# Two-layer modulated network: convolution-retention mixer, S5 mixer, MLPs

A Trainium2 kernel in Tile, and a series of changes to it. Each change is traced through the code, then its result is given.

The kernel keeps the residual as eight [128, 512] tiles in `xp` and runs a convolution and retention mixer, an MLP, an S5 mixer and a second MLP, each scaled and gated by columns of `mod` and `gs` computed from c. Most weight blocks are loaded through the `raw` pool and split into a rounded high part and a remainder, and `mm3` accumulates three products per block in PSUM tiles of the eight-slot pool `pp`. Generators in `self.bg` and `self.bg2` weave vector work and modulation blocks between the matrix products; `step` paces the first, and calls of `bg2` advance the second. The S5 matrices are built in SBUF, stored to DRAM tiles and read back in `s5`. Tile orders producers and consumers through slots and tracked accesses, and `keep_in_program_order` fixes the order of the sync loads and of pinned instructions.

## The inputs

The reference program's inputs, by name, type and shape:

~~~text
x: float32 [1, 512, 1024]
c: float32 [1, 1024]
norm_g: float32 [2, 2, 1024]
ada_w: float32 [2, 1024, 6144]
ada_b: float32 [2, 6144]
w_in: float32 [1, 1024, 3072]
conv_w: float32 [1, 31, 512]
conv_b: float32 [1, 512]
cln_g: float32 [1, 512]
cln_b: float32 [1, 512]
w_out: float32 [1, 1024, 1024]
s5_lam_re: float32 [1, 2, 64, 64]
s5_lam_im: float32 [1, 2, 64, 64]
s5_log_step: float32 [1, 2, 64]
s5_b_re: float32 [1, 2, 64, 64, 16]
s5_b_im: float32 [1, 2, 64, 64, 16]
s5_c_re: float32 [1, 2, 64, 16, 64]
s5_c_im: float32 [1, 2, 64, 16, 64]
s5_d: float32 [1, 1024]
w_glu_a: float32 [1, 1024, 1024]
w_glu_b: float32 [1, 1024, 1024]
w_fc1: float32 [2, 1024, 4096]
w_fc2: float32 [2, 4096, 1024]
norm_f: float32 [1024]
~~~

## The kernel

This version passes the check below. Parts that the changes do not touch are left out, as marked.

~~~python
import math
import numpy as np
import concourse.bacc as bacc
import concourse.bass as bass
import concourse.tile as tile
from concourse import mybir
from contextlib import ExitStack
from concourse.bass_utils import run_bass_kernel_spmd as _run
F32 = mybir.dt.float32
F32R = mybir.dt.float32r
I32 = mybir.dt.int32
AF = mybir.ActivationFunctionType
ALU = mybir.AluOpType
MUL, ADD, SUB = ALU.mult, ALU.add, ALU.subtract
P = 128
S = 512
D = 1024
NT = D // P
FF = 4096
HEADS = 4
TAPS = 31
G = 64
L = 8
NK = S // L
EPS = 1e-6
ADT = ((0, 12), (0, 13), (0, 14), (0, 15), (1, 18), (1, 19), (1, 12), (1, 13), (1, 14), (1, 15), (1, 20), (1, 21))
def _units(w):
    k, m = w.shape
    v = w.reshape(k // 1024, 8, P, m // P, P)
    return np.ascontiguousarray(v.transpose(3, 0, 2, 1, 4)).reshape(m // P, k // 1024, P, 1024)
def _consts():
    half = 64
    inv = 10000.0 ** (-np.arange(0, P, 2, dtype=np.float64) / P)
    ang = np.arange(S, dtype=np.float64)[None, :] * inv[:, None]
    rope = np.empty((P, 2, S), np.float32)
    rope[:half, 0] = rope[half:, 0] = np.cos(ang)
    rope[:half, 1] = -np.sin(ang)
    rope[half:, 1] = np.sin(ang)
    gam = 1.0 - 2.0 ** (-5.0 - np.arange(HEADS, dtype=np.float64))
    dist = np.abs(np.arange(896)[None, :] - 384 - np.arange(P)[:, None]).astype(np.float64)
# ... lines 41 to 49 left out
def _layout(i):
    f = {k: np.asarray(v) for k, v in i.items()}
    o = {}
    o["x"] = f["x"].reshape(S, NT, P).transpose(1, 2, 0)
    o["cT"] = f["c"].reshape(NT, P).T
    o["ng"] = f["norm_g"].reshape(4, NT, P).transpose(2, 0, 1).reshape(P, 4 * NT)
    o["nf"] = f["norm_f"].reshape(NT, P).T
    o["adn"] = f["ada_w"].reshape(2, 2, 4, P, 24, 256).transpose(0, 4, 1, 3, 2, 5).reshape(2, 24, 2, P, 1024)
    adt = [f["ada_w"][l][:, 256 * n:256 * n + 256].T.reshape(2, P, 1024) for l, n in ADT]
    o["adt"] = np.stack(adt)
    o["c_row"] = f["c"].reshape(1, 1024)
    o["adab"] = f["ada_b"].reshape(96, P).T
    w = f["w_in"][0]
    o["w_av"] = _units(w[:, 0:1024])
    o["w_qk"] = _units(w[:, 1024:2048])
    o["w_v"] = w[:, 2048:2560].reshape(4, 2, P, 512).transpose(0, 2, 1, 3).reshape(4, P, 1024)
    o["w_g"] = _units(w[:, 2560:3072])
    cw = f["conv_w"][0].reshape(TAPS, 4, P).transpose(2, 1, 0)
    o["cvw"] = cw.reshape(P, 4 * TAPS)
    o["cvp"] = np.concatenate([f[n][0].reshape(4, P).T for n in ("conv_b", "cln_g", "cln_b")], axis=1)
    o["w_out"] = _units(f["w_out"][0])
    o["w_ga"] = _units(f["w_glu_a"][0])
# ... lines 72 to 75 left out
    for n in ("lam_re", "lam_im"):
        o[n] = f["s5_" + n][0].transpose(0, 2, 1).reshape(P, G)
    o["lstep"] = np.repeat(f["s5_log_step"][0][:, None, :], 64, axis=1).reshape(P, G)
    bc = [f["s5_" + n][0].transpose(0, 3, 1, 2) for n in ("c_re", "c_im")]
    bc += [f["s5_" + n][0].transpose(0, 2, 1, 3) for n in ("b_re", "b_im")]
    o["bc"] = np.stack(bc, axis=2).reshape(P, 4, 8, 128).transpose(2, 0, 1, 3)
    bt = np.stack([f["s5_" + n][0].transpose(3, 1, 0, 2).reshape(16, 16, 512) for n in ("b_re", "b_im")], axis=2)
    o["bt"] = np.tile(bt.transpose(1, 0, 2, 3), (1, 8, 1, 1))
    dsk = np.zeros((16, G, 16), np.float32)
    dsk[np.arange(16), :, np.arange(16)] = f["s5_d"][0].reshape(G, 16).T
    o["dsk"] = dsk.reshape(16, 8, P).transpose(1, 0, 2)
    o.update(_consts())
    return {k: np.ascontiguousarray(v) for k, v in o.items()}
def _fit(fn, lo, hi, deg):
    x = np.cos(np.pi * (np.arange(400) + 0.5) / 400) * (hi - lo) / 2 + (hi + lo) / 2
    return np.polynomial.Chebyshev.fit(x, fn(x), deg, domain=[lo, hi]).convert(
        kind=np.polynomial.Polynomial).coef
class Stream:
    def __init__(self, kern, srcs, loads=3, splits=2):
        self.kern, self.srcs, self.loads, self.splits = kern, list(srcs), loads, splits
        self.raws, self.units = [], []
    def ahead(self, loads, splits):
        k = self.kern
        while self.srcs and len(self.raws) + len(self.units) < loads:
            self.raws.append(k.load_unit(self.srcs.pop(0)))
        while self.raws and len(self.units) < splits:
            self.units.append(k.split_unit(self.raws.pop(0)))
    def __next__(self):
        self.ahead(self.loads + 1, self.splits + 1)
        return self.units.pop(0)
class Kern:
    def __init__(self, tc, a):
        self.tc, self.nc, self.a = tc, tc.nc, a
        self.bg = []
        self.debt = 0.0
        self.fill = []
        self.pin = False
        self.stack = ExitStack()
    def step(self, us):
        self.debt += us
        while self.debt > 0 and self.bg:
            try:
                c = next(self.bg[0])
                self.debt -= c
                self.spent = getattr(self, 'spent', 0) + c
            except StopIteration:
                self.bg.pop(0)
        if not self.bg:
            self.debt = 0.0
    def drain(self, until=None):
        while self.bg and (until is None or until in self.bg):
            self.step(1.0)
    def psum(self):
        return self.pp.tile([P, 512], F32, name="ps", tag="ps")
    def work(self, shape=(P, 512), dt=F32):
        return self.wk.tile(list(shape), dt, name="wk", tag="wk")
    def mm(self, out, lhsT, rhs, start=True, stop=True, **kw):
        i = self.nc.tensor.matmul(out, lhsT=lhsT, rhs=rhs, start=start, stop=stop, **kw)
        if self.pin:
            self.tc.keep_in_program_order(i)
        return i
    def load(self, out, src):
        self.tc.keep_in_program_order(self.nc.sync.dma_start(out, src))
    def load_unit(self, src):
        raw = self.raw.tile([P, 1024], F32, name="raw", tag="raw")
        self.load(raw, src)
        return raw
    def split_unit(self, raw):
        nc = self.nc
        hi = self.wh.tile([P, 1024], F32R, name="wh", tag="wh")
        lo = self.wl.tile([P, 1024], F32R, name="wl", tag="wl")
        nc.scalar.copy(hi, raw)
        nc.vector.tensor_tensor(lo, raw, hi.bitcast(F32), SUB)
        return hi, lo, raw
    def unit(self, src):
        return self.split_unit(self.load_unit(src))
    def mm3(self, ps, w, k, x, first, last):
        hi, lo = w[0][:, k * P:(k + 1) * P], w[1][:, k * P:(k + 1) * P]
        self.mm(ps, hi, x[0], first, False)
        self.mm(ps, hi, x[1], False, False)
        self.mm(ps, lo, x[0], False, last)
    def gemm(self, src, count, xs, done, group=1, pace=0.0):
        gs = group if isinstance(group, (list, tuple)) else [group]
        m = gi = 0
        while m < count:
            g = min(gs[min(gi, len(gs) - 1)], count - m)
            gi += 1
            ws = [next(src) for _ in range(g)]
            pss = [self.psum() for _ in range(g)]
            ks = range(8)
            for n, k in enumerate(ks):
                for w, ps in zip(ws, pss):
                    self.mm3(ps, w, k, xs[k], n == 0, n == len(ks) - 1)
            for j, ps in enumerate(pss):
                done(m + j, ps)
                self.step(pace)
            m += g
    def split(self, src, dst=None, tag=("hh", "hl")):
        nc = self.nc
        hi = self.hp.tile([P, 512], F32R, name=tag[0], tag=tag[0])
        lo = self.hp.tile([P, 512], F32R, name=tag[1], tag=tag[1])
        nc.scalar.copy(hi, src)
        nc.vector.tensor_tensor(lo, src, hi.bitcast(F32), SUB)
        return hi, lo
    def col_sums(self, ps, col, tiles):
        for b in range(4):
            for n, t in enumerate(tiles):
                self.mm(ps[:, col + b:col + b + 1], t[:, b * P:(b + 1) * P], self.one,
                        n == 0, n == len(tiles) - 1)
    def rsqrt(self, ps, n, scale):
        nc = self.nc
        v = self.sm.tile([P, 16], F32, name="rv", tag="rv")[:, :n]
        r = self.sm.tile([P, 16], F32, name="rr", tag="rr")[:, :n]
        t = self.sm.tile([P, 16], F32, name="rt", tag="rt")[:, :n]
# ... lines 190 to 197 left out
    def bcast(self, ps, v):
        for b in range(4):
            self.mm(ps[:, b * P:(b + 1) * P], v[:, b:b + 1].broadcast_to([P, P]), self.ident)
    def add_sq(self, i, t, last=False):
        nc = self.nc
        if i == 0:
            self.ssq = self.acc.tile([P, 512], F32, name="ssq", tag="ssq")
            self.sqs = [self.ssq]
            nc.scalar.activation(self.ssq, t, AF.Square)
        else:
            sq = self.work()
            nc.scalar.activation(sq, t, AF.Square)
            if last:
                self.sqs.append(sq)
            else:
                nc.vector.tensor_tensor(self.ssq, self.ssq, sq, ADD)
# ... lines 214 to 232 left out
    def ada_ends(self):
        for d in self.ends:
            self.ada_end(*d)
    def norm_tiles(self, tiles, pb, gs, sh):
        nc, pin = self.nc, self.tc.keep_in_program_order
        hs = []
        def end():
            t, i, hi, lo = hs[-1]
            pin(nc.vector.scalar_tensor_tensor(lo, t, sh[:, i:i + 1], hi.bitcast(F32), ADD, SUB))
            hs[-1] = hi, lo
        for n, i in enumerate(tiles):
# ... lines 244 to 247 left out
            hi = self.hp.tile([P, 512], F32R, name="hh", tag="hh")
            lo = self.hp.tile([P, 512], F32R, name="hl", tag="hl")
# ... lines 250 to 253 left out
    def ada_load(self, l, n):
        return [self.load_unit(self.a["adn"][l, n, h]) for h in range(2)]
    def ada_mm(self, blk):
        l, n, raws = blk
        return l, n, *self.vecmat(self.cT, [lambda k: raws[k // 4][:, k % 4 * 256:(k % 4 + 1) * 256]])
    def vecmat(self, v, w):
        ps = self.psum()
        n = 256 // len(w)
        for c, part in enumerate(w):
            for h in range(2):
                for g in range(4):
                    k = 4 * h + g
                    self.mm(ps[32 * g:32 * g + 32, c * n:(c + 1) * n], v[:, k:k + 1].broadcast_to([P, 32]),
                            part(k), h == 0, h == 1, tile_position=(0, 32 * g))
        row = self.sm.tile([P, 256], F32, name="adr", tag="adr", bufs=3)
        self.nc.scalar.copy(row, ps[:, 0:256])
        return ps, row
    def vecmat_end(self, ps, row):
        for j in range(2):
            self.mm(ps[:, j:j + 1], row[:, j * P:(j + 1) * P], self.sel)
    def ada_end(self, l, n, ps, row):
        self.vecmat_end(ps, row)
        self.ada_out(l, n, ps[:, 0:2])
    def ada_out(self, l, n, v):
        nc = self.nc
        q = l * 48 + 2 * n
        i = nc.vector.tensor_tensor(self.mod[:, q:q + 2], v, self.adab[:, q:q + 2], ADD)
        if self.pin:
            self.tc.keep_in_program_order(i)
        w, c = n // 4, 2 * (n % 4)
        if w in (1, 4):
            c += (2 * l + (w == 4)) * NT
            nc.vector.scalar_tensor_tensor(self.gs[:, c:c + 2], self.mod[:, q:q + 2], 1.0,
                                           self.ng[:, c:c + 2], ADD, MUL)
    def ada(self, blk):
        self.ada_end(*self.ada_mm(blk))
    def ada_bg(self, l, ns):
        for n in ns:
            blk = (l, n, self.ada_load(l, n))
            yield 0.0
            self.ada(blk)
            yield 0.2
    def ada_dve(self, l, pool):
        nc = self.nc
        cb, sc = pool.tile([P, 1024], F32, name="cb"), pool.tile([P, 1024], F32, name="sc")
        self.load(cb, self.a["c_row"].broadcast_to([P, 1024]))
        nc.scalar.activation(sc, cb, AF.Sigmoid)
        nc.vector.tensor_tensor(cb, cb, sc, MUL)
        for b, (_, n) in enumerate(ADT):
            if ADT[b][0] != l:
                continue
            raws = [self.load_unit(self.a["adt"][b, h]) for h in range(2)]
            yield 0.2
            v = self.sm.tile([P, 16], F32, name="rv", tag="rv")[:, 0:2]
            for h, raw in enumerate(raws):
                nc.vector.scalar_tensor_tensor(raw, raw, 1.0, cb, MUL, MUL, accum_out=v[:, h:h + 1])
            self.ada_out(l, n, v)
    def ada_fill(self, l, n):
        self.fill = [(l, n + i, self.ada_load(l, n + i)) for i in range(2)]
    def modc(self, l, w):
        return self.mod[:, l * 48 + w * 8:l * 48 + w * 8 + 8]
    def gsc(self, l, w):
        return self.gs[:, (2 * l + w) * NT:(2 * l + w + 1) * NT]
    def mixer0(self):
        nc, tc, a = self.nc, self.tc, self.a
        with ExitStack() as st:
            mx = st.enter_context(tc.tile_pool(name="mx", bufs=1))
            cvw = mx.tile([P, 4 * TAPS], F32, name="cvw")
            cvp = mx.tile([P, 12], F32, name="cvp")
# ... lines 323 to 327 left out
            def ld(n):
                return [(0, n, self.ada_load(0, n)), (0, n + 4, self.ada_load(0, n + 4))]
            def units(us, k):
                for w, ps in us:
                    self.mm3(ps, w, k, hs[k], k == 0, k == 7)
            hs, us, cur = [], [], ld(0)
            with tc.tile_pool(name="first", bufs=4) as first:
                raws = []
                for s in order[:4]:
                    raw = first.tile([P, 1024], F32, name="rw", tag="rw")
# ... lines 338 to 340 left out
                pb = self.rstd()
                def tiles(n, cur):
                    for c in cur:
                        self.ada_end(*c)
                    hs.extend(self.norm_tiles((2 * n, 2 * n + 1), pb, self.gsc(0, 0), self.modc(0, 0)))
# ... lines 346 to 362 left out
            mx2 = st.enter_context(tc.tile_pool(name="mx2", bufs=1))
            rope = mx2.tile([P, 2, S], F32, name="rope")
            acc = [None] * 4
            sig = {}
            def conv(i, ap):
                ac = mx.tile([P, S], F32, name=f"cacc{i}", tag=f"cacc{i}")
                acc[i] = ac
                nc.scalar.activation(ac, ap[:, 0:S], AF.Identity, bias=cvp[:, i:i + 1],
                                     scale=cvw[:, i * TAPS:i * TAPS + 1])
                for t in range(1, TAPS):
                    nc.vector.scalar_tensor_tensor(ac, ap[:, t:t + S], cvw[:, i * TAPS + t:i * TAPS + t + 1],
                                                   ac, MUL, ADD)
                    yield 0.66
            def av_done(m, ps):
                i = m // 2
                if m % 2 == 0:
                    sg = self.work()
                    nc.scalar.activation(sg, ps, AF.Sigmoid)
                    sig[i] = sg
                    return
                ap = mx.tile([P, S + 30], F32, name="apad", tag="apad", bufs=2)
                nc.gpsimd.memset(ap[:, 0:15], 0.0)
                nc.gpsimd.memset(ap[:, S + 15:S + 30], 0.0)
                nc.vector.tensor_tensor(ap[:, 15:S + 15], ps, sig[i], MUL)
                self.bg.append(conv(i, ap))
            self.bg2 = self.ada_bg(0, [8, 9, 10, 11, 16, 17, 18, 19, 20, 21])
            def bg2():
                next(self.bg2, None)
            for m, ps in enumerate(pss):
                av_done(m, ps)
            src = Stream(self, order[4:] + [a["w_qk"][i, 0] for i in range(8)] + [a["w_v"][u] for u in range(4)] +
                         [a["w_g"][m, 0] for m in range(4)] + [a["w_out"][m, 0] for m in range(8)])
            self.gemm(src, 4, hs, lambda m, ps: (av_done(m + 4, ps), bg2()), pace=3.2)
            self.load(rope, a["k_rope"])
            qk = {}
            def rope_done(which):
                def f(m, ps):
                    t1 = self.work()
                    t2 = self.work()
                    sw = self.work()
                    nc.scalar.copy(sw[0:64], ps[64:128])
                    nc.scalar.copy(sw[64:128], ps[0:64])
                    nc.vector.tensor_tensor(t1, ps, rope[:, 0, :], MUL)
                    nc.vector.tensor_tensor(t2, sw, rope[:, 1, :], MUL)
                    r = mx2.tile([P, S], F32, name=f"{which}{m}", tag=f"{which}{m}")
                    nc.vector.tensor_tensor(r, t1, t2, ADD)
                    qk[which, m] = r
                    bg2()
                return f
            self.gemm(src, 4, hs, rope_done("q"), pace=2.6)
# ... lines 413 to 427 left out
            for t in range(4):
                v = mx2.tile([P, S], F32, name=f"v{t}", tag=f"v{t}")
# ... lines 430 to 432 left out
            def g_done(m, ps):
                sg = self.work()
                nc.scalar.activation(sg, ps, AF.Sigmoid)
                g = mx2.tile([P, S], F32, name=f"g{m}", tag=f"g{m}")
                nc.vector.tensor_tensor(g, ps, sg, MUL)
                gt[m] = g
            def load_dec(h):
                dec = mx2.tile([P, 896], F32, name="dec", tag="dec", bufs=3)
                self.load(dec, a["k_dec"][:, h, :])
                return dec
# ... lines 443 to 446 left out
            def scores(h):
# ... lines 448 to 451 left out
                for j in range(4):
                    ps = self.psum()
                    self.mm(ps, qk["k", h][:, j * P:(j + 1) * P], qk["q", h])
                    t = mx2.tile([P, S], F32, name="pm", tag="pm", bufs=6)
                    nc.vector.tensor_tensor(t, ps, dec[:, (3 - j) * P:(3 - j) * P + S], MUL)
                    pm[h].append(t)
            def values(h):
                rp = self.psum()
                for j in range(4):
                    self.mm(rp, vt[j][:, h * P:(h + 1) * P], pm[h][j], j == 0, j == 3)
                sq = self.work()
                nc.scalar.activation(sq, rp, AF.Square)
                nc.vector.tensor_tensor(gt[h], rp, gt[h], MUL)
                self.col_sums(stat, 4 * h, [sq])
            def gate_unit(m):
                self.gemm(src, 1, hs, lambda _, ps: g_done(m, ps), pace=2.0)
            as_ = []
            def ln_mean():
                pm_ = self.psum()
                for i in range(4):
                    self.mm(pm_, self.mean.broadcast_to([P, P]), acc[i], i == 0, i == 3)
                sqs = []
                for i in range(4):
                    nc.vector.tensor_tensor(acc[i], acc[i], pm_, SUB)
                    self.add_sq(i, acc[i])
            def ln_rstd():
                ps = self.psum()
                self.col_sums(ps, 0, [self.ssq])
                return self.rsqrt(ps, 4, 1.0 / 512)
# ... lines 481 to 490 left out
            for h in range(HEADS):
# ... lines 492 to 502 left out
                self.step(2.0)
                bg2()
            ws = [next(src) for _ in range(4)]
            pss = [self.psum() for _ in ws]
            def out_units(ks, xs):
                for k in ks:
                    for w, ps in zip(ws, pss):
                        self.mm3(ps, w, k, xs[k], k == 0, k == 7)
            out_units(range(4), as_)
            r = self.rsqrt(stat, 16, 1.0 / P)
            rs = []
            for h in range(HEADS):
                pb = self.psum()
                self.bcast(pb, r[:, 4 * h:4 * h + 4])
                nc.vector.tensor_tensor(gt[h], gt[h], pb, MUL)
                rs.append(self.split(gt[h]))
            out_units(range(4, 8), as_ + rs)
            st.close()
            self.open_fp()
            gate = self.modc(0, 2)
            for _ in self.bg2:
                pass
            dp = ExitStack()
            dve = self.ada_dve(0, dp.enter_context(tc.tile_pool(name="cb", bufs=1, reuse_waits="tile")))
            def o_done(m, ps):
                xn = self.xp.tile([P, S], F32, name="x", tag="x")
                nc.vector.scalar_tensor_tensor(
                    xn.rearrange("p (j k) -> p k j", j=L), ps.rearrange("p (k j) -> p k j", j=L),
                    gate[:, m:m + 1], self.x[m].rearrange("p (k j) -> p k j", j=L), MUL, ADD)
                self.x[m] = xn
                self.add_sq(m, xn, m == 7)
                self.pre(0, m)
                next(dve, None)
                if m == 4:
                    for _ in dve:
                        pass
                    self.ada_fill(0, 22)
            for m, ps in enumerate(pss):
                o_done(m, ps)
            del ws
            self.gemm(src, 4, as_ + rs, lambda m, ps: o_done(m + 4, ps))
            dp.close()
    def open_fp(self):
        self.fp = self.stack.enter_context(
            self.tc.tile_pool(name="fp", bufs=8, side="right", reuse_waits="tile"))
    def pre(self, l, i):
        nc = self.nc
        if i == 0:
            self.xg = []
        g = self.gsc(l, 1)[:, i:i + 1]
        hi = self.fp.tile([P, 512], F32R, name="fh", tag="fh")
        lo = self.fp.tile([P, 512], F32R, name="fl", tag="fl")
        nc.scalar.activation(hi, self.x[i], AF.Identity, scale=g)
        nc.vector.scalar_tensor_tensor(lo, self.x[i], g, hi.bitcast(F32), MUL, SUB)
        self.xg.append((hi, lo))
    def mlp(self, l, pace=0.0, each=lambda n: None):
        nc, a = self.nc, self.a
        src = []
        for q in range(4):
            src += [a[f"fc1_{l}"][q * 8 + m, 0] for m in range(8)] + [a[f"fc2_{l}"][m, q] for m in range(8)]
        src = Stream(self, src, 1, 1)
        gate, shift = self.modc(l, 5), self.modc(l, 3)
        ws = [next(src) for _ in range(2)]
        pss = [self.psum() for _ in ws]
        def ahead(*ks):
            def f():
                for k in ks:
                    for w, ps in zip(ws, pss):
                        self.mm3(ps, w, k, self.xg[k], k == 0, k == 7)
            return f
        vm = []
        def shifts():
            vm.extend(self.vecmat(shift, [lambda k, w=w: w[2][:, k * P:(k + 1) * P] for w in ws]))
# ... lines 576 to 582 left out
        cm = self.sm.tile([P, 2], F32, name="cm", tag="cm", bufs=1)
# ... lines 584 to 586 left out
        for q in range(4):
            fs = []
            def f_done(m, ps, c=None):
# ... lines 590 to 597 left out
                hi = self.fp.tile([P, 512], F32R, name="fh", tag="fh")
                lo = self.fp.tile([P, 512], F32R, name="fl", tag="fl")
# ... lines 600 to 610 left out
            def o_done(m, ps):
                nc.vector.scalar_tensor_tensor(self.x[m], ps, gate[:, m:m + 1], self.x[m], MUL, ADD)
                if q == 3:
                    self.add_sq(m, self.x[m], m == 7)
                each(16 * q + 8 + m)
                if q == 3 and m == 5 and l == 0:
                    self.ada_fill(1, 10)
            self.gemm(src, 8, fs, o_done, pace=pace)
    def ops(self):
        V = self.nc.vector
        cost = [0.0]
        def charge(o):
            n = 1
            for d in o.shape[1:]:
                n *= d
            cost[0] += 0.07 + n / 960.0
        def take():
            c, cost[0] = cost[0], 0.0
            return c
        def tt(o, x, y, op=MUL):
            V.tensor_tensor(o, x, y, op)
            charge(o)
        def ts(o, x, s1, s2=None, op0=MUL, op1=None):
            V.tensor_scalar(o, x, s1, s2, op0, op1 if op1 is not None else (ADD if s2 is not None else ALU.bypass))
            charge(o)
        def stt(o, x, s, y, op0, op1):
            V.scalar_tensor_tensor(o, x, s, y, op0, op1)
            charge(o)
        def cp(o, x):
            V.tensor_copy(o, x)
            charge(o)
        def cmul(orr, oi, ar, ai, br, bi, t1, t2):
            tt(t1, ar, br)
            tt(t2, ai, bi)
            tt(orr, t1, t2, SUB)
            tt(t1, ar, bi)
            tt(t2, ai, br)
            tt(oi, t1, t2, ADD)
        return tt, ts, stt, cp, cmul, take
    def s5_powers(self, w1, w2, fr, fi, wo):
        nc, tc, a = self.nc, self.tc, self.a
        V = nc.vector
        tt, ts, stt, cp, cmul, take = self.ops()
        cnt = [0]
        def small():
            cnt[0] += 1
            return pa.tile([P, G], F32, name=f"s{cnt[0]}", tag=f"s{cnt[0]}")
        def wide():
            return pa.tile([P, 512], F32, name="wd", tag="wd", bufs=4)
        with tc.tile_pool(name="pa", bufs=1, reuse_waits="tile") as pa:
            t1, t2, t3, t4, t5 = (small() for _ in range(5))
            lr, li, dt, ph = small(), small(), small(), small()
            sgn = pa.tile([P, 1], F32, name="sgn")
            ki = pa.tile([P, G], I32, name="ki")
# ... lines 665 to 670 left out
            MAGIC = 12582912.0
# ... lines 672 to 735 left out
            pr = pa.tile([P, 9, G], F32, name="pr")
            pi = pa.tile([P, 9, G], F32, name="pi")
# ... lines 738 to 770 left out
            def unit(r, i):
                tt(t1, r, r)
                tt(t2, i, i)
                tt(t1, t1, t2, ADD)
                ts(t1, t1, -0.5, 1.5, MUL, ADD)
                tt(r, r, t1)
                tt(i, i, t1)
            def square(r, i):
                tt(t1, r, r)
                tt(t2, i, i)
                stt(i, i, 2.0, r, MUL, MUL)
                tt(r, t1, t2, SUB)
# ... lines 783 to 793 left out
            lo_r = pa.tile([P, G, 8], F32, name="lor")
            lo_i = pa.tile([P, G, 8], F32, name="loi")
            up_r = pa.tile([P, G, 8], F32, name="upr")
            up_i = pa.tile([P, G, 8], F32, name="upi")
            q1g = w1.rearrange("p (g m) -> p g m", m=8)
            q2g = w2.rearrange("p (g m) -> p g m", m=8)
            for rr, ii in ((lo_r, lo_i), (up_r, up_i)):
                nc.gpsimd.memset(rr[:, :, 0], 1.0)
                nc.gpsimd.memset(ii[:, :, 0], 0.0)
                for n in (1, 2, 4):
                    br = er.rearrange("p (g o) -> p g o", o=1).broadcast_to([P, G, n])
                    bi = ei.rearrange("p (g o) -> p g o", o=1).broadcast_to([P, G, n])
                    cmul(rr[:, :, n:2 * n], ii[:, :, n:2 * n], rr[:, :, 0:n], ii[:, :, 0:n], br, bi,
                         q1g[:, :, 0:n], q2g[:, :, 0:n])
# ... lines 808 to 810 left out
                yield take()
            fpr, fpi = (wide().rearrange("p (m g) -> p m g", m=8) for _ in range(2))
            br = gr.rearrange("p (o g) -> p o g", o=1).broadcast_to([P, 8, G])
            bi = gi.rearrange("p (o g) -> p o g", o=1).broadcast_to([P, 8, G])
            cmul(fpr, fpi, pr[:, 1:9], pi[:, 1:9], br, bi, q1, q2)
            yield take()
            win = []
            for src, t in ((pr, wo[0]), (pi, wo[1])):
                cp(t[0:64], src[0:64, 0:8].rearrange("p m g -> p g m"))
                cp(t[64:128], src[64:128, 0:8].rearrange("p m g -> p g m")[:, :, ::-1])
                yield take()
            for src in (fpr, fpi):
                t = wide().rearrange("p (g m) -> p g m", m=8)
                cp(t[0:64], src[0:64].rearrange("p m g -> p g m")[:, :, ::-1])
                cp(t[64:128], src[64:128].rearrange("p m g -> p g m"))
                win.append(t)
                yield take()
            for r in range(2):
                pst = self.psum()
                for b in range(4):
                    nc.tensor.transpose(pst[:, b * P:(b + 1) * P],
                                        win[r].rearrange("p g m -> p (g m)")[:, b * P:(b + 1) * P], self.ident)
                w = (w1, w2)[r]
                nc.scalar.copy(w, pst)
                for b in range(4):
                    nc.gpsimd.dma_start(self.d_pw[r, :, b * 16:(b + 1) * 16, :].rearrange("j g q -> g j q"),
                                      w[:, b * P:(b + 1) * P])
                yield 0.0
            B = 8
            for b in range(G // B):
                gsl = slice(b * B, (b + 1) * B)
                tb = [wide(), wide()]
                v4 = lambda t: t.rearrange("p (g u l) -> p g u l", g=B, u=8)
                ur = up_r[:, gsl].rearrange("p g (u o) -> p g u o", o=1).broadcast_to([P, B, 8, 8])
                ui = up_i[:, gsl].rearrange("p g (u o) -> p g u o", o=1).broadcast_to([P, B, 8, 8])
                lr_ = lo_r[:, gsl].rearrange("p g (o l) -> p g o l", o=1).broadcast_to([P, B, 8, 8])
                li_ = lo_i[:, gsl].rearrange("p g (o l) -> p g o l", o=1).broadcast_to([P, B, 8, 8])
                cmul(v4(tb[0]), v4(tb[1]), ur, ui, lr_, li_, v4(w1), v4(w2))
                for r in range(2):
                    nc.gpsimd.dma_start(self.d_tab[b, :, r], tb[r])
                yield take()
    def s5_matrices(self, pl):
        nc, tc, a = self.nc, self.tc, self.a
        tt, ts, stt, cp, cmul, take = self.ops()
        def put(o, i):
            tc.keep_in_program_order(nc.gpsimd.dma_start(o, i))
        w1 = pl.tile([P, 512], F32, name="w1")
        w2 = pl.tile([P, 512], F32, name="w2")
        fri = pl.tile([P, 2, G], F32, name="fri")
        wori = pl.tile([P, 2, G, 8], F32, name="wori")
        fr, fi = fri[:, 0], fri[:, 1]
        wo = [wori[:, 0], wori[:, 1]]
        yield from self.s5_powers(w1, w2, fr, fi, wo)
        B = 8
        with tc.tile_pool(name="pb", bufs=1, reuse_waits="tile") as pb_:
            def tl(n, shape, bufs=2):
                return pb_.tile([P] + shape, F32, name=n, tag=n, bufs=bufs)
            def load(h):
                gh = slice(h * 4, h * 4 + 4)
                pb = tl("pb", [2, 512])
                bt = tl("bt", [2, 512])
                for r in range(2):
                    put(pb[:, r, :], self.d_pw[r:r + 1, :, gh, :].rearrange(
                        "o j g q -> j o (g q)").broadcast_to([8, 16, 512]))
                put(bt, a["bt"][h])
                return pb, bt
            def load_bc(b):
                bc = tl("bc", [4, B, 16])
                dk = pb_.tile([16, B, 16], F32, name="dk", tag="dk", bufs=2)
                put(bc.rearrange("p r g c -> p r (g c)"), a["bc"][b])
                put(dk.rearrange("p g c -> p (g c)"), a["dsk"][b])
                return bc, dk
# ... lines 883 to 886 left out
                def join():
                    put(self.d_kk[:, gq, 0:112], kr[1, :, :, 0:112])
                    put(self.d_kk[:, gq, 112:240], kr[0])
                def row(j):
                    return lambda: put(dt_[j], self.d_kk[:, gq, (7 - j) * 16:(7 - j) * 16 + P])
                return [lambda: None, lambda: None, join, lambda: None] + [row(j) for j in range(L)]
            def next_late():
                if late:
                    late.pop(0)()
# ... lines 896 to 975 left out
    def s5(self):
        nc, tc, a = self.nc, self.tc, self.a
        B = 8
        N = B * 66
        tiles = dict(bufs=1, reuse_waits="tile")
        def pin(i):
            return tc.keep_in_program_order(i)
        def tt(*args):
            pin(nc.vector.tensor_tensor(*args))
        with tc.tile_pool(name="s5", **tiles) as sp:
            mats = {}
            def load(b, *names):
                if b > 7:
                    return
                gsl = slice(b * B, (b + 1) * B)
                for n in names:
                    shape, src = {"wi": ([P, B, 2, P], self.d_wi[:, gsl]), "cs": ([P, 2, B * NK], self.d_tab[b]),
                                  "tt": ([P, B, P], self.d_t[:, gsl]), "e": ([P, B, 2, P], self.d_e[:, gsl])}[n]
                    t = sp.tile(shape, F32, name=n, tag=n, bufs=2)
                    self.load(t, src)
                    mats[n, b] = t
# ... lines 997 to 1000 left out
            U = 4
# ... lines 1002 to 1004 left out
            sr = sp.tile([P, 2, B, 66], F32, name="sr")
            nc.vector.memset(sr[:, :, :, 0:66:65], 0.0)
            dcys = []
            for n in range(2):
                d = sp.tile([P, B, 66], F32, name=f"dcy{n}")
# ... lines 1010 to 1012 left out
            def decays(b):
                d = dcys[b % 2]
                m = self.m8[:, b * B:(b + 1) * B].rearrange("p (g o) -> p g o", o=1)
                pin(nc.scalar.copy(d[0:64, :, 1:66], m[0:64].broadcast_to([64, B, 65])))
                pin(nc.scalar.copy(d[64:128, :, 0:65], m[64:128].broadcast_to([64, B, 65])))
            def turn(out, src):
                n = src.shape[0]
                i = nc.tensor.transpose(out, src, self.ident[0:n, 0:n])
                if self.pin:
                    pin(i)
            hs, us, mid_u = [], [], {}
            def turn_u(i):
# ... lines 1025 to 1027 left out
                t = sp.tile([64, B, 4, 2, 16], F32, name="tu", tag="tu")
# ... lines 1029 to 1031 left out
            def turn_u2(i):
                t = mid_u.pop(i)
                ps = self.psum()
                for g in range(B):
                    turn(ps[:, g * NK:(g + 1) * NK], t[:, g])
                u = self.hp.tile([P, B, NK], F32, name="hl", tag="hl")
                pin(nc.scalar.copy(u, ps.rearrange("p (g k) -> p g k", g=B)))
                us.append(u)
# ... lines 1040 to 1049 left out
            def scan(b, sps, mid):
# ... lines 1051 to 1059 left out
                for r in range(2):
                    xt = sp.tile([P, 2 + N], F32, name="xt", tag=f"xt{r}", bufs=1)
# ... lines 1062 to 1068 left out
                for r in range(2):
# ... lines 1070 to 1072 left out
                    o = sp.tile([P, B, NK], F32, name="hx", tag=f"hx{r}", bufs=1)
# ... lines 1074 to 1077 left out
            def outputs(b, hx):
# ... lines 1079 to 1086 left out
                zy = sp.tile([64, L, 2, 4, 16], F32, name="zy", tag="zy")
# ... lines 1088 to 1092 left out
            def turn_z(b):
                zy = yt.pop(b)
                ps = self.psum()
                for i in range(L):
                    turn(ps[:, i * NK:(i + 1) * NK], zy[:, i])
                hi = self.hp.tile([P, 512], F32R, name="hh", tag="hh")
                pin(nc.scalar.copy(hi, ps))
                zs.append((hi, ps))
            def low(b):
                hi, ps = zs[b]
                lo = self.hp.tile([P, 512], F32R, name="hl", tag="hl")
                tt(lo, ps, hi.bitcast(F32), SUB)
                zs[b] = (hi, lo)
            gate = self.modc(1, 2)
            keep = {}
            def done(n, ps):
                m = n // 2
                if n % 2 == 0:
                    sg = self.work()
                    nc.scalar.activation(sg, ps, AF.Sigmoid)
                    keep[m] = sg
                    return
                t = self.work()
                nc.vector.tensor_tensor(t, ps, keep.pop(m), MUL)
                nc.vector.scalar_tensor_tensor(self.x[m], t, gate[:, m:m + 1], self.x[m], MUL, ADD)
                self.add_sq(m, self.x[m], m == 7)
                if pres is None:
                    self.pre(1, m)
                else:
                    pres.append(m)
            pss, pres = [], []
            def glu(b, ws, pss):
                for w, ps in zip(ws, pss):
                    self.mm3(ps, w, b, zs[b], b == 0, b == 7)
            decays(0)
            pb = self.rstd()
            ws = [self.split_unit(r) for r in raws]
            for i in range(8):
                t = self.work()
                nc.vector.scalar_tensor_tensor(t, self.x[i], self.gsc(1, 0)[:, i:i + 1], pb, MUL, MUL)
                h = self.hp.tile([P, 512], F32, name="hh", tag="hh")
                nc.scalar.activation(h, t, AF.Identity, bias=self.modc(1, 0)[:, i:i + 1])
                hs.append(h)
                if i < 2:
                    turn_u(i)
                    turn_u2(i)
                if i == 0:
                    sps = inputs(0)
                    nc.scalar.activation(self.work()[:, 0:1], us[0][:, 0, 0:1], AF.Gelu_apprx_tanh)
                if i == 1:
                    self.ada_ends()
            load(1, "cs")
            self.pin = True
            load(2, "wi")
            load(1, "tt", "e")
            for b in range(8):
# ... lines 1149 to 1153 left out
                if b == 7:
                    adas = [self.ada_mm(blk) for blk in adas]
                    w2 = []
                    for r, tag in zip(raws, ("wi", "wi", "e")):
                        t = sp.tile([P, B, 2, P], F32R, name="w2", tag=tag, bufs=2).rearrange("p g r c -> p (g r c)")
# ... lines 1159 to 1161 left out
                if b + 1 < 8:
                    decays(b + 1)
                    sps = inputs(b + 1)
                load(b + 3, "wi")
                load(b + 2, "cs")
                if b >= 1:
                    load(b + 1, "tt", "e")
                if b + 2 < 8:
                    turn_u2(b + 2)
                if b == 4:
                    raws = [self.load_unit(s) for s in srcs[U:U + 3]]
                if b == 5:
                    adas = [(1, n, self.ada_load(1, n)) for n in (16, 17)]
                if b >= 1:
                    if not pss:
                        pss = [self.psum() for _ in ws]
                    glu(b - 1, ws, pss)
                outputs(b, hx)
            for r, w in zip(raws, w2):
                tt(w[1], r, w[0].bitcast(F32), SUB)
            for m in adas:
                self.ada_end(*m)
            src = Stream(self, srcs[U + len(w2):])
            src.ahead(3, 0)
            p2 = [self.psum(), self.psum()]
            for k in range(3):
                glu(k, w2, p2)
            turn_z(7)
            for k in range(3, 5):
                glu(k, w2, p2)
            low(7)
            glu(7, ws, pss)
            self.pin = False
            for n, ps in enumerate(pss):
                done(n, ps)
            src.ahead(3, 3)
            p2.append(self.psum())
            for k in range(5, 8):
                glu(k, w2[:2], p2)
            for n in range(2):
                done(n + U, p2[n])
            for k in range(8):
                glu(k, w2[2:], p2[2:])
            done(U + 2, p2[2])
        self.open_fp()
        for i in pres:
            self.pre(1, i)
        pres = None
        with tc.tile_pool(name="cb", **tiles) as cbp:
            self.bg.append(self.ada_dve(1, cbp))
            self.gemm(src, 14 - k, zs, lambda n, ps: done(n + k, ps), pace=0.25)
            self.drain()
            self.ada_fill(1, 22)
            self.gemm(src, 2, zs, lambda n, ps: done(n + 14, ps))
    def run(self, out):
        nc, tc, a = self.nc, self.tc, self.a
        PS, DR = bass.MemoryType.PSUM, bass.MemoryType.DRAM
        with tc.tile_pool(name="cst", bufs=1) as cst, \
                tc.tile_pool(name="xp", bufs=10) as self.xp, \
                tc.tile_pool(name="hp", bufs=8) as self.hp, \
                tc.tile_pool(name="raw", bufs=7) as self.raw, \
                tc.tile_pool(name="wh", bufs=4) as self.wh, \
                tc.tile_pool(name="wl", bufs=4) as self.wl, \
                tc.tile_pool(name="wk", bufs=8) as self.wk, \
                tc.tile_pool(name="acc", bufs=1) as self.acc, \
                tc.tile_pool(name="sm", bufs=2) as self.sm, \
                tc.tile_pool(name="dr", bufs=1, space=DR) as dr, \
                tc.tile_pool(name="pp", bufs=8, space=PS) as self.pp:
            def ct(name, shape):
                return cst.tile(shape, F32, name=name)
# ... lines 1232 to 1245 left out
            for i in range(8):
                x = self.xp.tile([P, S], F32, name="x", tag="x")
# ... lines 1248 to 1260 left out
            self.d_tab = dr.tile([8, P, 2, 512], F32, name="d_tab")
            self.d_pw = dr.tile([2, 8, G, P], F32, name="d_pw")
            self.d_e = dr.tile([P, G, 2, P], F32, name="d_e")
            self.d_wi = dr.tile([P, G, 2, P], F32, name="d_wi")
            self.d_kr = dr.tile([16, P, P], F32, name="d_kr")
            self.d_t = dr.tile([P, G, P], F32, name="d_t")
            self.d_kk = dr.tile([16, G, 240], F32, name="d_kk")
            self.mixer0()
            with tc.tile_pool(name="pl", bufs=1, reuse_waits="tile") as pl:
# ... lines 1270 to 1287 left out
def build(body, arrays, out_shape, out_name="out"):
    nc = bacc.Bacc("TRN2", target_bir_lowering=False, num_devices=1)
    args = {n: nc.dram_tensor(n, v.shape, mybir.dt.from_np(v.dtype), kind="ExternalInput").ap()
            for n, v in arrays.items()}
    out = nc.dram_tensor(out_name, out_shape, F32, kind="ExternalOutput").ap()
# ... lines 1293 to 1296 left out
def kernel(**inputs):
    arrays = _layout(inputs)
    o = build(lambda tc, a, out: Kern(tc, a).run(out), arrays, (NT, P, S))
    o = o.reshape(D, L, NK).transpose(2, 1, 0).reshape(1, S, D)
    return np.ascontiguousarray(o)
~~~

## The check

Each version is built for the chip and then run in the instruction-level simulator with its race detector on. The run must end, and the outputs must be finite and agree with the reference within bounds. A version can fail by a data race (a PSUM bank conflict among them), a semaphore race, a deadlock, NaN or inf, wrong values, a read of memory that it has not written, or a refusal by the build. The simulator fills memory that was never written with NaN and refuses most reads of bytes that still belong to an earlier tile. Tile gives a tile its slot at its first write; tiles of one tag take their slots in the order in which the code first writes them, while other ready work may be reordered; a deadlock over slots is found when the kernel is built.

## Change 1, to the kernel above

~~~diff
--- before.py
+++ after.py
@@ -293,21 +293,19 @@
             yield 0.0
             self.ada(blk)
             yield 0.2
-    def ada_dve(self, l, pool):
+    def ada_dve(self, l, ns):
         nc = self.nc
-        cb, sc = pool.tile([P, 1024], F32, name="cb"), pool.tile([P, 1024], F32, name="sc")
-        self.load(cb, self.a["c_row"].broadcast_to([P, 1024]))
-        nc.scalar.activation(sc, cb, AF.Sigmoid)
-        nc.vector.tensor_tensor(cb, cb, sc, MUL)
-        for b, (_, n) in enumerate(ADT):
-            if ADT[b][0] != l:
-                continue
-            raws = [self.load_unit(self.a["adt"][b, h]) for h in range(2)]
+        for n in ns:
+            raws = [self.load_unit(self.a["adt"][ADT.index((l, n)), h]) for h in range(2)]
             yield 0.2
-            v = self.sm.tile([P, 16], F32, name="rv", tag="rv")[:, 0:2]
+            v = self.sm.tile([P, 16], F32, name="rv", tag="rv")
             for h, raw in enumerate(raws):
-                nc.vector.scalar_tensor_tensor(raw, raw, 1.0, cb, MUL, MUL, accum_out=v[:, h:h + 1])
-            self.ada_out(l, n, v)
+                for k in range(2):
+                    half = raw[:, k * 512:(k + 1) * 512]
+                    nc.vector.scalar_tensor_tensor(half, half, 1.0, self.cb[k], MUL, MUL,
+                                                   accum_out=v[:, 2 * k + h:2 * k + h + 1])
+            nc.vector.tensor_tensor(v[:, 4:6], v[:, 0:2], v[:, 2:4], ADD)
+            self.ada_out(l, n, v[:, 4:6])
     def ada_fill(self, l, n):
         self.fill = [(l, n + i, self.ada_load(l, n + i)) for i in range(2)]
     def modc(self, l, w):
@@ -523,7 +521,15 @@
             for _ in self.bg2:
                 pass
             dp = ExitStack()
-            dve = self.ada_dve(0, dp.enter_context(tc.tile_pool(name="cb", bufs=1, reuse_waits="tile")))
+            def cbs():
+                cb = dp.enter_context(tc.tile_pool(name="cb", bufs=1, reuse_waits="tile")).tile([P, 1024], F32, name="cb")
+                self.load(cb, a["c_row"].broadcast_to([P, 1024]))
+                self.cb = [cb[:, 0:512], cb[:, 512:1024]]
+                for t in self.cb:
+                    sg = self.work()
+                    nc.scalar.activation(sg, t, AF.Sigmoid)
+                    nc.vector.tensor_tensor(t, t, sg, MUL)
+            dve = self.ada_dve(0, [12, 13, 14, 15])
             def o_done(m, ps):
                 xn = self.xp.tile([P, S], F32, name="x", tag="x")
                 nc.vector.scalar_tensor_tensor(
@@ -532,6 +538,8 @@
                 self.x[m] = xn
                 self.add_sq(m, xn, m == 7)
                 self.pre(0, m)
+                if m == 0:
+                    cbs()
                 next(dve, None)
                 if m == 4:
                     for _ in dve:
@@ -541,6 +549,10 @@
                 o_done(m, ps)
             del ws
             self.gemm(src, 4, as_ + rs, lambda m, ps: o_done(m + 4, ps))
+            for k in range(2):
+                t = self.xp.tile([P, S], F32, name="x", tag="x")
+                nc.scalar.copy(t, self.cb[k])
+                self.cb[k] = t
             dp.close()
     def open_fp(self):
         self.fp = self.stack.enter_context(
@@ -1207,8 +1219,9 @@
         for i in pres:
             self.pre(1, i)
         pres = None
-        with tc.tile_pool(name="cb", **tiles) as cbp:
-            self.bg.append(self.ada_dve(1, cbp))
+        self.bg.append(self.ada_dve(1, [18, 19, 12, 13, 14, 15, 20, 21]))
+        if True:
+            k = U + len(w2)
             self.gemm(src, 14 - k, zs, lambda n, ps: done(n + k, ps), pace=0.25)
             self.drain()
             self.ada_fill(1, 22)
~~~

The change computes silu(c) once in mixer0, keeps its halves in two `xp` tiles, and makes both `ada_dve` runs sum products half by half. Two things are to be checked: whether the ten `x` slots of `xp` hold the residual tiles and both `self.cb` halves until `ada_dve(1, ...)` finishes, and whether `v[:, 4:6]` adds, for each output column, the partial sums of matching halves of `raw` and `self.cb`.

`run` writes eight `x` tiles and `o_done` eight more, in a pool of ten slots. Each old tile is named for the last time by the `scalar_tensor_tensor` that writes its `xn`, so after `m == 7` eight `xn` hold eight slots and two are free for the two `t`. Later updates in `mlp` and in `done` of `s5` write `self.x[m]` in place and take no slot. Eight plus two is ten, so both halves can stay until `self.drain()` ends `ada_dve(1, ...)`. The copies stand before `dp.close()`, so no later line reads the `cb` tile.

`half` is columns `k * 512:(k + 1) * 512` of `raw`, and `self.cb[k]` holds the same 512 entries of silu(c); `cbs()` fills it at `m == 0`, ahead of the first `next(dve, None)`. The sums go to column `2 * k + h`: output 0 has columns 0 and 2, output 1 has 1 and 3. Adding `v[:, 0:2]` to `v[:, 2:4]` pairs 0 with 2 and 1 with 3. Tile sees the accumulator writes and orders the add behind them, so `ada_out` gets both full 1,024-term sums.

Verdict: it passes the check.

Result: the version passed the check.

## Change 2, on top of change 1

~~~diff
--- before.py
+++ after.py
@@ -549,10 +549,6 @@
                 o_done(m, ps)
             del ws
             self.gemm(src, 4, as_ + rs, lambda m, ps: o_done(m + 4, ps))
-            for k in range(2):
-                t = self.xp.tile([P, S], F32, name="x", tag="x")
-                nc.scalar.copy(t, self.cb[k])
-                self.cb[k] = t
             dp.close()
     def open_fp(self):
         self.fp = self.stack.enter_context(
~~~

The change removes the copies of the two `self.cb` halves into `xp` tiles at the end of `mixer0`, so that `self.cb` keeps naming the `cb` tile itself. Two things are to be checked: whether `xp` gives later `x` tiles their slots correctly with two fewer allocations, and whether the bytes behind `self.cb` still belong to the `cb` tile whenever `ada_dve(1, ...)` reads them.

`run` and `o_done` write sixteen `x` tiles into ten slots, and each old one is last named by the `scalar_tensor_tensor` that writes its successor. Eight stay live and two slots are spare, so a wait in `xp` is only for reads written earlier.

`dp.close()` ends the pool `cb`, whose tile spans 4,096 bytes per partition, while `self.cb` still points into it. The next pool opened, right after `self.mixer0()`, is `pl`, with `w1` and `w2` of 2,048 bytes each, and it takes over those bytes. They pass on only after the tile's last access, which is now the `scalar_tensor_tensor` of `ada_dve(1, ...)` at the end of `s5`.

That read needs a `raw` tile from `self.load`, kept in program order behind the `load` of `"cs"` from `self.d_tab`. `s5_powers` stores `d_tab` after a `cmul` that uses `w1` and `w2` as scratch. So `w1` waits for the last read of `cb`, that read for its `raw` load, that load for the `d_tab` load, and the `d_tab` load for a store that needs `w1`. The circle is closed and scheduling deadlocks.

Verdict: it deadlocks.

Result: the version deadlocked.

~~~text
DeadlockException: Deadlock detected!
  line 1308, in kernel: o = build(lambda tc, a, out: Kern(tc, a).run(out), arrays, (NT, P, S))
  line 1302, in build: with tile.TileContext(nc, schedule_with_timeline_sim=True) as tc:
~~~

## Change 3, to the kernel above

~~~diff
--- before.py
+++ after.py
@@ -825,17 +825,18 @@
                 cp(t[64:128], src[64:128].rearrange("p m g -> p g m"))
                 win.append(t)
                 yield take()
-            for r in range(2):
-                pst = self.psum()
-                for b in range(4):
-                    nc.tensor.transpose(pst[:, b * P:(b + 1) * P],
-                                        win[r].rearrange("p g m -> p (g m)")[:, b * P:(b + 1) * P], self.ident)
-                w = (w1, w2)[r]
-                nc.scalar.copy(w, pst)
-                for b in range(4):
-                    nc.gpsimd.dma_start(self.d_pw[r, :, b * 16:(b + 1) * 16, :].rearrange("j g q -> g j q"),
-                                      w[:, b * P:(b + 1) * P])
-                yield 0.0
+            def turns():
+                for r in range(2):
+                    pst = self.psum()
+                    for b in range(4):
+                        nc.tensor.transpose(pst[:, b * P:(b + 1) * P],
+                                            win[r].rearrange("p g m -> p (g m)")[:, b * P:(b + 1) * P], self.ident)
+                    win[r] = None
+                    w = wide()
+                    nc.scalar.copy(w, pst)
+                    for b in range(4):
+                        nc.gpsimd.dma_start(self.d_pw[r, :, b * 16:(b + 1) * 16, :].rearrange("j g q -> g j q"),
+                                            w[:, b * P:(b + 1) * P])
             B = 8
             for b in range(G // B):
                 gsl = slice(b * B, (b + 1) * B)
@@ -849,6 +850,8 @@
                 for r in range(2):
                     nc.gpsimd.dma_start(self.d_tab[b, :, r], tb[r])
                 yield take()
+                if b == 0:
+                    turns()
     def s5_matrices(self, pl):
         nc, tc, a = self.nc, self.tc, self.a
         tt, ts, stt, cp, cmul, take = self.ops()
~~~

The change moves the `win` transposes and the `d_pw` stores behind the first `d_tab` block and stages them in `wide()` tiles instead of `w1` and `w2`. Two things are to be checked: whether each `wd` tile's first write finds one of the four slots whose earlier tile has no reads left, and whether every `d_pw` store is issued before `load(h)` in `s5_matrices` reads it.

From `fpr` on, the `wd` tiles are first written in the order `fpr`, `fpi`, `win[0]`, `win[1]`, two `tb` of block 0, two `w`, then two `tb` per block. With four slots, each finds one free at the latest once the tile four places earlier and those before it are done. The two `tb` of block 0 come four places after `fpr` and `fpi`, last read by the `cp` calls that fill `win`. Each `w` comes four places after `win[r]`, whose last readers are the four transposes into `pst`, and the `scalar.copy` that writes `w` already waits for those. Block 1 comes four places after the first `tb` pair, read by the `d_tab` stores; block 2 comes four places after the `w` pair, read by the `d_pw` stores. Every wait is for a read written earlier, so no circle forms.

`turns()` runs when the generator resumes after block 0, and its loop variable `b` is local to it. Its eight stores cover both `r` and all 64 groups. `yield from self.s5_powers(w1, w2, fr, fi, wo)` finishes before `load(h)` is reached, and `d_pw` is a Tile DRAM tile, so the read waits for the completion of those stores.

Verdict: it passes the check.

Result: the version passed the check.
